# A change to a kernel

A Trainium2 kernel in Tile. Each change is traced through the code before it is run; then its result is given, and at the end why.

## The inputs

From the reference program:

~~~python
D_MODEL = 2048
BATCH = 1
SEQ = 256
DEPTH = 2
N_MIXERS = 2
NORM_EPS = 1e-6
SSD_EXPAND = 2
SSD_D_INNER = SSD_EXPAND * D_MODEL
SSD_HEAD_DIM = 64
SSD_N_HEADS = SSD_D_INNER // SSD_HEAD_DIM
SSD_N_GROUPS = 8
SSD_HEADS_PER_GROUP = SSD_N_HEADS // SSD_N_GROUPS
SSD_D_STATE = 128
SSD_CONV_WIDTH = 4
SSD_CHUNK = 128
SSD_CONV_DIM = SSD_D_INNER + 2 * SSD_N_GROUPS * SSD_D_STATE
SSD_IN_DIM = SSD_D_INNER + SSD_CONV_DIM + SSD_N_HEADS
DA_N_HEADS = 16
DA_HEAD_DIM = D_MODEL // DA_N_HEADS // 2
DA_V_DIM = 2 * DA_HEAD_DIM
Q_BLOCK = 128
D_FF = -(-8 * D_MODEL // (3 * 256)) * 256
kernel_name = "hybrid_ssd_diffattn_sandwich"
_drawn_inputs = setup_inputs
def setup_inputs(seed: int = 0) -> dict:
    key = jax.random.key(seed)
    ks = jax.random.split(key, 24)
    n_ssd = (DEPTH + 1) // 2
    n_att = DEPTH // 2
    f32 = jnp.float32
    def nrm(k, shape, scale):
        return jax.random.normal(k, shape, f32) * scale
    def gain(k, shape):
        return 1.0 + 0.02 * jax.random.normal(k, shape, f32)
    dt = jnp.exp(jax.random.uniform(ks[12], (n_ssd, SSD_N_HEADS), f32)
                 * (math.log(0.1) - math.log(0.001)) + math.log(0.001))
    return {
        "x": jax.random.normal(ks[0], (BATCH, SEQ, D_MODEL), f32),
        "norm_mix_pre": gain(ks[1], (DEPTH, D_MODEL)),
        "norm_mix_post": gain(ks[2], (DEPTH, D_MODEL)),
        "norm_ffn_pre": gain(ks[3], (DEPTH, D_MODEL)),
        "norm_ffn_post": gain(ks[4], (DEPTH, D_MODEL)),
        "ffn_w_gate": nrm(ks[5], (DEPTH, D_MODEL, D_FF), D_MODEL ** -0.5),
        "ffn_w_up": nrm(ks[6], (DEPTH, D_MODEL, D_FF), D_MODEL ** -0.5),
        "ffn_w_down": nrm(ks[7], (DEPTH, D_FF, D_MODEL), D_FF ** -0.5),
        "ssd_w_in": nrm(ks[8], (n_ssd, D_MODEL, SSD_IN_DIM), D_MODEL ** -0.5),
        "ssd_conv_w": nrm(ks[9], (n_ssd, SSD_CONV_WIDTH, SSD_CONV_DIM), SSD_CONV_WIDTH ** -0.5),
        "ssd_conv_b": nrm(ks[10], (n_ssd, SSD_CONV_DIM), 0.02),
        "ssd_dt_bias": dt + jnp.log(-jnp.expm1(-dt)),
        "ssd_a_log": jnp.log(jax.random.uniform(ks[11], (n_ssd, SSD_N_HEADS), f32, 1.0, 16.0)),
        "ssd_d": gain(ks[13], (n_ssd, SSD_N_HEADS)),
        "ssd_norm": gain(ks[14], (n_ssd, SSD_D_INNER)),
        "ssd_w_out": nrm(ks[15], (n_ssd, SSD_D_INNER, D_MODEL), SSD_D_INNER ** -0.5),
        "da_w_qkv": nrm(ks[16], (n_att, D_MODEL, 3 * D_MODEL), D_MODEL ** -0.5),
        "da_lambda_q1": nrm(ks[17], (n_att, DA_HEAD_DIM), 0.1),
        "da_lambda_k1": nrm(ks[18], (n_att, DA_HEAD_DIM), 0.1),
        "da_lambda_q2": nrm(ks[19], (n_att, DA_HEAD_DIM), 0.1),
        "da_lambda_k2": nrm(ks[20], (n_att, DA_HEAD_DIM), 0.1),
        "da_subln": gain(ks[21], (n_att, DA_V_DIM)),
        "da_w_out": nrm(ks[22], (n_att, D_MODEL, D_MODEL), D_MODEL ** -0.5),
    }
def setup_inputs(seed=0):
    import zlib
    import numpy as np
    out = dict(_drawn_inputs(seed))
    spreads = {}
    factors = {'norm_ffn_post': 3.293,
     'ssd_d': 10.078,
     'da_lambda_k1': 11.421,
     'da_lambda_q2': 4.13,
     'da_lambda_k2': 6.134,
     'da_subln': 40.672}
    for name, (base, spread) in spreads.items():
        noise = np.random.default_rng([zlib.crc32(name.encode()), seed]).standard_normal(out[name].shape)
        drawn = base * np.exp(spread * noise) if base else spread * noise
        out[name] = __import__('jax').numpy.asarray(drawn.astype(out[name].dtype))
    for name, factor in factors.items():
        out[name] = (out[name] * factor).astype(out[name].dtype)
    return out
~~~

## The kernel

This version passes the check below. Parts that the changes do not touch are left out, as marked.

~~~python
import math
from collections import deque
from contextlib import ExitStack
import concourse.bass as bass
import concourse.tile as tile
from concourse import mybir
from concourse._compat import with_exitstack
from concourse.masks import make_causal_mask, make_identity, make_upper_triangular
F32 = mybir.dt.float32
F32R = mybir.dt.float32r
AF = mybir.ActivationFunctionType
ALU = mybir.AluOpType
AX = mybir.AxisListType
P = 128
S = 256
NT = 2
D = 2048
KD = D // P
DI = 4096
NH = 64
FF = 5632
NFC = FF // 512
EPS = 1e-6
LAMBDA_INIT = 0.8 - 0.6 * math.exp(-0.3)
NEG = -1e30
WARM = 15
LAG = 4
LAG2 = 2
SEVEN = (2, 4, 6)
SEVEN_G = (2, 3, 4, 6)
SEVEN_F = (3, 2, 4, 6)
PARTS = [((10, 0, 1), (20, 0, 21, 1, 2, 3), {0: (21, 2), 2: (0, 21, 2)}),
# ... lines 33 to 35 left out
def trunk_kernel(ctx, tc, x_rows, x_cols, vec_cols, vec64, post_rows, lam_rows,
# ... lines 37 to 39 left out
    PSUM = bass.MemoryType.PSUM
    const = ctx.enter_context(tc.tile_pool(name="const", bufs=1))
    small = ctx.enter_context(tc.tile_pool(name="small", bufs=2))
    gapp = ctx.enter_context(tc.tile_pool(name="gapp", bufs=1))
    gap1 = gapp.tile([P, 8], F32, name="gap1")
    nc.gpsimd.memset(gap1, 0.0)
    mpool = ctx.enter_context(tc.tile_pool(name="mpool", bufs=2))
    actp = ctx.enter_context(tc.tile_pool(name="actp", bufs=8))
    rawp = ctx.enter_context(tc.tile_pool(name="rawp", bufs=3))
    ssd_ctx = ExitStack()
    hlA = ssd_ctx.enter_context(tc.tile_pool(name="hlA", bufs=4))
    accp = ctx.enter_context(tc.tile_pool(name="accp", bufs=4, space=PSUM))
    auxp = ctx.enter_context(tc.tile_pool(name="auxp", bufs=4, space=PSUM))
    dramp = ctx.enter_context(tc.tile_pool(name="dramp", bufs=1, space=bass.MemoryType.DRAM))
    def aux(name):
        return auxp.tile([P, 512], F32, tag="aux", name=name)
    ident = const.tile([P, P], F32, name="ident")
    make_identity(nc, ident)
    cols = const.tile([P, vec_cols.shape[1]], F32, name="cols")
    nc.scalar.dma_start(cols, vec_cols)
    o = 0
    def take(n):
        nonlocal o
        o += n
        return cols[:, o - n:o]
# ... lines 65 to 70 left out
    mhalf = const.tile([P, 1], F32, name="mhalf")
    nc.vector.memset(mhalf, -0.5)
    table = const.tile([P, 1], F32, name="table")
    nc.scalar.activation(table, mhalf, AF.Exp)
    def rstd_of(ss, n, name, eps=EPS):
        w = ss.shape[1]
        ms = small.tile([P, w], F32, tag=f"ms{w}", name=f"ms_{name}", bufs=4)
        nc.vector.tensor_scalar(ms, ss, 1.0 / n, eps, op0=ALU.mult, op1=ALU.add)
        r = small.tile([P, w], F32, tag=f"rs{w}", name=f"rs_{name}", bufs=6)
        e = mhalf if w == 1 else mhalf.to_broadcast([P, w])
        nc.gpsimd.tensor_tensor(r, ms, e, op=ALU.pow)
        return r
    gap0 = const.tile([P, 88], F32, name="gap0")
    nc.gpsimd.memset(gap0, 0.0)
    xT = [const.tile([P, 4, 2, S], F32R, name=f"xT{n}") for n in range(4)]
    xT_hi, xT_lo = [x[:, :, 0] for x in xT], [x[:, :, 1] for x in xT]
    def x_stat(kt, t):
        sl = slice(t * P, (t + 1) * P)
        return xT_hi[kt // 4][:, kt % 4, sl], xT_lo[kt // 4][:, kt % 4, sl]
# ... lines 90 to 93 left out
    def raw_tile():
        deep[1] += 1
        if deep[0] and deep[1] % 5 in (1, 3):
            return mpool.tile([P, 4, 512], F32, tag="m", name="rawm")
        return rawp.tile([P, 4, 512], F32, tag="raw", name="raw")
    def load(src):
        raw = rawp.tile([P, 4, 512], F32, tag="raw", name="raw")
        nc.sync.dma_start(raw, src)
        return raw
    def prep(raw, scale=None):
# ... lines 104 to 106 left out
        hi = hl[0].tile([P, w, 512], F32R, tag="hi", name=f"hi{i}")
        lo = hl[0].tile([P, w, 512], F32R, tag="lo", name=f"lo{i}")
# ... lines 109 to 117 left out
    def halves(src, scale=None, raw=None):
        raw = load(src) if raw is None else raw
        w = hl[1]
        for e in range(0, 4, w):
            hi, lo = prep(raw[:, e:e + w], scale and scale[e:e + w])
            for k in range(0, w, 2):
                yield hi[:, k:k + 2], lo[:, k:k + 2]
    deferred = []
    step_no = [0]
    def later(k, fn):
        at = step_no[0] + k
        i = len(deferred)
        while i and deferred[i - 1][0] > at:
            i -= 1
        deferred.insert(i, (at, fn))
    def tick():
        step_no[0] += 1
        while deferred and deferred[0][0] <= step_no[0]:
            deferred.pop(0)[1]()
    def lookup(dct, key):
        while key not in dct:
            deferred.pop(0)[1]()
        return dct[key]
    def flush(keep=0):
        while len(pending) > keep:
            pending.popleft()()
    def mv(blocks, stat, evac, lag, scale=None, loaded=(), cut=False):
        acc = {}
        last = 2 * len(blocks) - 1
        def run(i, t, hi, lo):
            if i == 0:
                acc[t] = accp.tile([P, 512], F32, tag="acc", name="acc")
# ... lines 150 to 152 left out
            for cs in (slice(0, 256), slice(256, 512)) if end else (slice(0, 512),):
                if end:
                    acc[t] = accp.tile([P, 512], F32, tag="acc", name="acc")
# ... lines 156 to 165 left out
        for b, src in enumerate(blocks):
            raw = loaded[b] if b < len(loaded) else None
            sc = scale(2 * b) + scale(2 * b + 1) if scale else None
            for i, (hi, lo) in enumerate(halves(src, sc, raw), 2 * b):
                run(i, 0, hi, lo)
                pending.append(lambda i=i, hi=hi, lo=lo: run(i, 1, hi, lo))
                flush(lag)
                tick()
    def mvs(jobs, order, stat, lag):
        acc = {}
        def run(job, i, t, hi, lo):
            blocks, evac = jobs[job]
            last = 2 * len(blocks) - 1
            if i == 0:
                acc[job, t] = accp.tile([P, 512], F32, tag="acc", name="acc")
            for j in range(2):
                xh, xl = stat(i, j, t)
                for q, (a, b) in enumerate(((xh, hi), (xh, lo), (xl, hi))):
                    nc.tensor.matmul(acc[job, t], a, b[:, j], start=(i == 0 and j == 0 and q == 0),
                                     stop=(i == last and j == 1 and q == 2))
            if i == last:
                evac(t, acc[job, t])
        for job, b in order:
            for i, (hi, lo) in enumerate(halves(jobs[job][0][b]), 2 * b):
                run(job, i, 0, hi, lo)
                pending.append(lambda job=job, i=i, hi=hi, lo=lo: run(job, i, 1, hi, lo))
                flush(lag)
                tick()
    def ws(blocks, evac):
        flush()
        acc = [accp.tile([P, 512], F32, tag="acc", name="acc") for _ in range(4)]
# ... lines 197 to 210 left out
    def pair(blocks, stat, seven, form, done):
# ... lines 212 to 214 left out
        def mm(k, st, hi, lo, last):
            first = k not in acc
            if first:
                acc[k] = (auxp.tile([P, 512], F32, tag="aux", name="cp") if isinstance(k, str) else
                          accp.tile([P, 512], F32, tag="acc", name="acc"))
            for q, (a, b) in enumerate(((st[0], hi), (st[0], lo), (st[1], hi))):
                nc.tensor.matmul(acc[k], a, b, start=first and q == 0, stop=last and q == 2)
        ss = {}
        for kp, src in enumerate(blocks):
# ... lines 224 to 226 left out
            if kp in seven:
                nc.gpsimd.dma_start(raw[:, 0:1], src[0][:, 1:2], accum_op=ALU.add)
            if kp not in seven:
                hi, lo = prep(raw)
                for t in range(NT):
                    for c, e in ((0, 2), (1, 0)):
                        for j in range(2):
                            mm((t, c), stat(kp, j, t), hi[:, e + j], lo[:, e + j], kp == end and j == 1)
                        if kp == end:
                            done(t, c, acc[(t, c)], ss)
                    tick()
                continue
            last = kp == seven[-1]
            hi, lo = prep(raw[:, 1:4])
            sh = hl[0].tile([P, 4, 512], F32R, tag="hi", name=f"sh{seq[0]}")
            sl = hl[0].tile([P, 4, 512], F32R, tag="lo", name=f"sl{seq[0]}")
            nc.vector.tensor_tensor(raw[:, 2], raw[:, 2], raw[:, 0], op=ALU.add)
            nc.scalar.copy(sh[:, 0], raw[:, 0])
            nc.scalar.copy(sh[:, 2], raw[:, 2])
            nc.vector.tensor_tensor(raw[:, 1], raw[:, 2], raw[:, 1], op=ALU.subtract)
            nc.scalar.copy(sh[:, 1], raw[:, 1])
            nc.vector.tensor_tensor(raw[:, 3], raw[:, 3], raw[:, 2], op=ALU.add)
            nc.scalar.copy(sh[:, 3], raw[:, 3])
            nc.vector.tensor_tensor(sl[:, 0:3], raw[:, 0:3], sh[:, 0:3].bitcast(F32), op=ALU.subtract)
            nc.vector.tensor_tensor(sl[:, 3], raw[:, 3], sh[:, 3].bitcast(F32), op=ALU.subtract)
            mm("p1", stat(kp, 0, 0), hi[:, 1], lo[:, 1], last)
            mm((0, 0), stat(kp, 1, 0), hi[:, 2], lo[:, 2], False)
            mm((0, 1), form(kp, 3), hi[:, 0], lo[:, 0], False)
            tick()
            mm("p6", form(kp, 2), sh[:, 2], sl[:, 2], last)
            mm("p5", form(kp, 1), sh[:, 1], sl[:, 1], last)
            mm("p7", form(kp, 0), sh[:, 0], sl[:, 0], last)
            mm((1, 0), stat(kp, 1, 1), sh[:, 3], sl[:, 3], False)
            tick()
            if last:
                s1, u, w, x = (t512(n) for n in ("s1", "su", "sw", "sx"))
                nc.scalar.copy(s1, acc["p1"])
                nc.vector.tensor_tensor(u, acc["p6"], s1, op=ALU.subtract)
                nc.vector.tensor_tensor(w, acc["p5"], u, op=ALU.add)
                nc.vector.tensor_tensor(u, acc["p7"], u, op=ALU.add)
                nc.vector.tensor_tensor(x, acc["p7"], w, op=ALU.add)
                ss.update({(0, 0): (s1, ALU.add), (0, 1): (w, ALU.add), (1, 0): (u, ALU.subtract), (1, 1): (x, ALU.add)})
    def split(dst_hi, dst_lo, src):
        nc.scalar.copy(dst_hi, src)
        nc.vector.tensor_tensor(dst_lo, src, dst_hi.bitcast(F32), op=ALU.subtract)
    def act_piece(src, name, scale=None):
        pt = aux(f"pt_{name}").rearrange("p (a b) -> p a b", a=4)
        for j in range(4):
            nc.tensor.transpose(pt[:, j], src[:, j * P:(j + 1) * P], ident)
        hi = actp.tile([P, 4, P], F32R, tag="acth", name=f"ah_{name}")
        lo = actp.tile([P, 4, P], F32R, tag="actl", name=f"al_{name}")
        if scale is None:
            split(hi, lo, pt)
        else:
            nc.scalar.activation(hi, pt, AF.Copy, scale=scale)
            nc.vector.scalar_tensor_tensor(lo, pt, scale, hi.bitcast(F32), op0=ALU.mult, op1=ALU.subtract)
        return hi, lo
    def row_sumsq(dst, src, junk):
        nc.scalar.activation(junk, src, AF.Square, accum_out=dst)
    def make_rstd_bc(dst, rs, diag):
        dgs = [diag() for _ in range(NT)]
        for t in range(NT):
            nc.gpsimd.tensor_scalar(dgs[t], ident, rs[t], None, op0=ALU.mult)
        def spread():
            pb = aux("pb")
            for t in range(NT):
                nc.tensor.matmul(pb[:, t * P:(t + 1) * P], ones, dgs[t], start=True, stop=True)
            nc.vector.tensor_copy(dst, pb[:, :S])
        return spread
    ones = const.tile([P, P], F32, name="ones")
    nc.gpsimd.memset(ones, 1.0)
    rstd_bc = const.tile([P, S], F32, name="rstd_bc")
    s4 = ssd_ctx.enter_context(tc.tile_pool(name="s4", bufs=5))
    s2 = ssd_ctx.enter_context(tc.tile_pool(name="s2", bufs=8))
    s1 = ssd_ctx.enter_context(tc.tile_pool(name="s1", bufs=2))
    pw_ = aux("pwarm")
    for _ in range(WARM):
        nc.tensor.matmul(pw_[:, :P], ones, ones, start=True, stop=True)
    z0_raw, xcs, xc_tiles = [], [], []
    for k2 in range(KD // 2):
        if k2 % 4 == 0:
            xc4 = mpool.tile([P, 4, 2, S], F32, tag="m", name="xc")
            xc_tiles.append(xc4)
        xcs.append(xc4[:, k2 % 4])
        nc.sync.dma_start(xcs[k2], x_cols[:, 2 * k2:2 * k2 + 2])
        if k2 < 6:
            if k2 % 2 == 0:
                z0_raw.append(rawp.tile([P, 4, 512], F32, tag="raw", name="raw"))
            ks = slice(k2 % 2 * 2, k2 % 2 * 2 + 2)
            nc.sync.dma_start(z0_raw[-1][:, ks], w_zxbc[0, k2 // 2][:, ks])
    x_made = set()
    def x_first(kt):
        if kt in x_made:
            return
        x_made.add(kt)
        xc = xcs[kt // 2][:, kt % 2]
        sc = pre_cols[0][:, kt:kt + 1]
        h = xT_hi[kt // 4][:, kt % 4]
        nc.scalar.activation(h, xc, AF.Copy, scale=sc)
        nc.vector.scalar_tensor_tensor(xT_lo[kt // 4][:, kt % 4], xc, sc, h.bitcast(F32),
                                       op0=ALU.mult, op1=ALU.subtract)
    def x_first_stat(i, j, t):
        x_first(2 * i + j)
        return x_stat(2 * i + j, t)
    dts = {}
    def dt_load():
        dts["raw"] = rawp.tile([P, KD, NH], F32, tag="raw", name="dtraw")
        nc.sync.dma_start(dts["raw"], w_dt)
    def dt_split():
        dts["hi"] = hlA.tile([P, KD, NH], F32R, tag="hi", name="dthi")
        dts["lo"] = hlA.tile([P, KD, NH], F32R, tag="lo", name="dtlo")
        split(dts["hi"], dts["lo"], dts["raw"])
    def dt_product():
        pdt = dts["p"] = accp.tile([P, 512], F32, tag="acc", name="pdt")
        for kt in range(KD):
            xh, xl = xT_hi[kt // 4][:, kt % 4], xT_lo[kt // 4][:, kt % 4]
            for q, (w, xx) in enumerate(((dts["hi"], xh), (dts["hi"], xl), (dts["lo"], xh))):
                nc.tensor.matmul(pdt[:NH, :S], w[:, kt], xx, start=(kt == 0 and q == 0),
                                 stop=(kt == KD - 1 and q == 2))
    rs0, rh0 = [], []
    def squares(e):
        q = xc_tiles[e].rearrange("p a e s -> p (a e s)")
        for k in (0, 1024):
            nc.scalar.activation(q[:, k:k + 1024], q[:, k:k + 1024], AF.Square)
        for w in (1024, 512):
            nc.vector.tensor_tensor(q[:, :w], q[:, :w], q[:, w:2 * w], op=ALU.add)
        return q
    def row_stats():
        for kt in range(KD):
            x_first(kt)
        qa, qb = sq[0], squares(1)
        nc.vector.tensor_tensor(qa[:, :512], qa[:, :512], qb[:, :512], op=ALU.add)
        nc.vector.tensor_tensor(qa[:, :S], qa[:, :S], qa[:, S:2 * S], op=ALU.add)
        pss = aux("pss")
        for t in range(NT):
            nc.tensor.matmul(pss[:, t:t + 1], qa[:, t * P:(t + 1) * P], ones[:, :1], start=True, stop=True)
        for t in range(NT):
            rs0.append(rstd_of(pss[:, t:t + 1], D, f"in{t}"))
            r = const.tile([P, 1], F32, name=f"rh0_{t}")
            nc.vector.tensor_scalar(r, rs0[t], 0.5, None, op0=ALU.mult)
            rh0.append(r)
    sq = []
    cwh = s1.tile([P, 48, 4], F32, tag="cwh", name="cwh", bufs=1)
    cbh = s1.tile([P, 48], F32, tag="cbh", name="cbh", bufs=1)
    def halve():
        nc.vector.tensor_scalar(cwh, conv_w, 0.5, None, op0=ALU.mult)
        nc.vector.tensor_scalar(cbh, conv_b, 0.5, None, op0=ALU.mult)
    tri = s1.tile([P, P], F32, tag="tri", name="tri", bufs=1)
    make_upper_triangular(nc, tri, 1.0, diag=True)
    v64 = s1.tile([NH, 2], F32, tag="v64", name="v64", bufs=1)
    nc.scalar.dma_start(v64, vec64)
    def ht(tag, name):
        return s1.tile([NH, S], F32, tag=tag, name=name, bufs=1)
    dt_tok = s1.tile([P, 2, NH], F32, tag="dt_tok", name="dt_tok", bufs=1)
    ac_tok = s1.tile([P, 2, NH], F32, tag="ac_tok", name="ac_tok", bufs=1)
    ex_tok = s1.tile([P, 2, NH], F32, tag="ex_tok", name="ex_tok", bufs=1)
    acum_d = dramp.tile([NH, S], F32, name="acum_d")
    dtr, ta, tb, tcx = ht("dtr", "dtr"), ht("ta", "ta"), ht("tb", "tb"), ht("tc", "tcx")
    def dt_chain():
        nc.vector.tensor_tensor(dtr, dts["p"][:NH, :S], rstd_bc[:NH], op=ALU.mult)
        nc.vector.tensor_scalar(dtr, dtr, v64[:, 0:1], None, op0=ALU.add)
        nc.vector.scalar_tensor_tensor(ta, dtr, -1.0, dtr, op0=ALU.mult, op1=ALU.max)
        nc.scalar.activation(ta, ta, AF.Exp, scale=-1.0)
        nc.vector.tensor_scalar(tb, ta, 2.0, None, op0=ALU.add)
        nc.vector.reciprocal(tb, tb)
        nc.vector.tensor_tensor(ta, ta, tb, op=ALU.mult)
        nc.vector.tensor_tensor(tb, ta, ta, op=ALU.mult)
        nc.vector.tensor_scalar(tcx, tb, 1.0 / 17, 1.0 / 15, op0=ALU.mult, op1=ALU.add)
        for k in (13, 11, 9, 7, 5, 3, 1):
            nc.vector.tensor_tensor(tcx, tcx, tb, op=ALU.mult)
            nc.vector.tensor_scalar(tcx, tcx, 1.0 / k, None, op0=ALU.add)
        nc.vector.tensor_tensor(tcx, tcx, ta, op=ALU.mult)
        nc.vector.tensor_scalar(dtr, dtr, 0.0, None, op0=ALU.max)
        nc.vector.scalar_tensor_tensor(dtr, tcx, 2.0, dtr, op0=ALU.mult, op1=ALU.add)
        aexp = s1.tile([NH, 1], F32, tag="aexp", name="aexp", bufs=1)
        nc.scalar.activation(aexp, v64[:, 1:2], AF.Exp)
        nc.vector.tensor_scalar(ta, dtr, aexp, -1.0, op0=ALU.mult, op1=ALU.mult)
        onesh = s1.tile([NH, P], F32, tag="onesh", name="onesh", bufs=1)
        nc.gpsimd.memset(onesh, 1.0)
        for c in range(2):
            cs = slice(c * P, (c + 1) * P)
            nc.vector.tensor_tensor_scan(tb[:, cs], onesh, ta[:, cs], 0.0, op0=ALU.mult, op1=ALU.add)
        nc.scalar.activation(tcx[:, :P], tb[:, :P], AF.Exp, scale=-1.0, bias=tb[:, P - 1:P])
        nc.scalar.activation(tcx[:, P:], tb[:, P:], AF.Exp)
        nc.sync.dma_start(acum_d, tb)
    def dt_token():
        pq = aux("pdt_tok")
        for k, (src, dst) in enumerate(((dtr, dt_tok), (tb, ac_tok), (tcx, ex_tok))):
            for c in range(2):
                sl = slice((k * 2 + c) * NH, (k * 2 + c + 1) * NH)
                nc.tensor.transpose(pq[:, sl], src[:, c * P:(c + 1) * P], ident[:NH, :NH])
        for k, dst in enumerate((dt_tok, ac_tok, ex_tok)):
            nc.vector.tensor_copy(dst, pq[:, k * 2 * NH:(k + 1) * 2 * NH].rearrange("p (c h) -> p c h", c=2))
    def conv_silu(ps, ch, dst):
        v = s1.tile([P, S], F32, tag="v", name="v", bufs=2)
        nc.scalar.activation(v, ps, AF.Identity, scale=cwh[:, ch, 3:4], bias=cbh[:, ch:ch + 1])
        for k in range(3):
            nc.vector.scalar_tensor_tensor(v[:, 3 - k:], ps[:, :S - 3 + k], cwh[:, ch, k:k + 1], v[:, 3 - k:],
                                           op0=ALU.mult, op1=ALU.add)
        th = s1.tile([P, S], F32, tag="th", name="th", bufs=2)
        nc.scalar.activation(th, v, AF.Tanh)
        nc.vector.scalar_tensor_tensor(dst, th, 1.0, v, op0=ALU.add, op1=ALU.mult)
    def conv_chunk(blocks, ch0, dst, then=None):
        xs, lows = {}, {}
        def conv():
            for ct in range(4):
                x = xs[ct]
                nc.vector.tensor_tensor(x, x, lows[ct], op=ALU.add)
                nc.vector.tensor_tensor(x, x, rstd_bc, op=ALU.mult)
                conv_silu(x, ch0 + ct, x)
        def evac(ct, ps, pl):
            if ct % 2 == 0:
                tk = s1.tile([P, 2, S], F32, tag="tk", name="tk")
                lows.update({ct + e: tk[:, e] for e in range(2)})
            xs[ct] = dst(ct)
            nc.scalar.copy(xs[ct], ps)
            nc.scalar.copy(lows[ct], pl)
            if ct == 3:
                later(1, conv)
                if then:
                    then()
        ws(blocks, evac)
    bT, cT = {}, {}
    def bc_chunk(which, half):
        def dst(ct):
            g = half * 4 + ct
            d = (bT, cT)[which][g] = s1.tile([P, S], F32, tag="bc", name="bc", bufs=8)
            return d
        conv_chunk([w_zxbc[16 + 2 * which + half, k] for k in range(4)], 32 + 8 * which + 4 * half, dst)
    ssd_act = {}
    def decay_load(g, c):
        mt = s4.tile([P, 8, P], F32, tag="s4", name="mt")
        nc.sync.dma_start(mt, acum_d[g * 8:g * 8 + 8, c * P:(c + 1) * P].partition_broadcast(P))
        return mt
    def decay(g, c, mt, cbm):
        for h in range(8):
            nc.scalar.activation(mt[:, h], mt[:, h], AF.Relu, scale=-1.0,
                                 bias=ac_tok[:, c, g * 8 + h:g * 8 + h + 1])
        nc.scalar.activation(mt, mt, AF.Exp, scale=-1.0)
        nc.vector.tensor_tensor(mt, mt, cbm[:, c].unsqueeze(1).to_broadcast([P, 8, P]), op=ALU.mult)
    def products_cb(g, st):
        pcb = aux("pcb")[:, :3 * P].rearrange("p (k q) -> p k q", k=3)
        nc.tensor.matmul(pcb[:, 0:2], bT[g][:, :P], cT[g], start=True, stop=True)
        nc.tensor.matmul(pcb[:, 2], bT[g][:, P:], cT[g][:, P:], start=True, stop=True)
        st["cbm"] = s1.tile([P, 2, P], F32, tag="cbm", name="cbm", bufs=1)
        nc.vector.tensor_tensor(st["cbm"], pcb[:, 0:3:2], tri.unsqueeze(1).to_broadcast([P, 2, P]), op=ALU.mult)
        st["cb"] = s1.tile([P, P], F32, tag="dg", name="cbx")
        nc.scalar.copy(st["cb"], pcb[:, 1])
    zs, ys, gated = {}, {}, {}
    def z_chunk(g, stat=lambda i, j, t: x_stat(2 * i + j, t), loaded=()):
        def z_evac(t, ps):
            z = zs[(t, g)] = s2.tile([P, 512], F32, tag="zs", name="zs", bufs=2)
            th = s2.tile([P, 512], F32, tag="t2", name="zth")
            nc.scalar.activation(th, ps, AF.Tanh, scale=rh0[t])
            nc.vector.scalar_tensor_tensor(z, th, 1.0, ps, op0=ALU.add, op1=ALU.mult)
            gate_group(g, t)
        mv([w_zxbc[g, k] for k in range(4)], stat, z_evac, 1, loaded=loaded)
    def x_chunk(g):
        st, mts = {}, {}
        def dst(ct):
            if ct == 0:
                st["x"] = s4.tile([P, 4, S], F32, tag="s4", name="xg")
            return st["x"][:, ct]
        later(4, lambda: mts.update({c: decay_load(g, c) for c in range(2)}))
        later(6, lambda: products_cb(g, st))
        for c in range(2):
            later(6 + c, lambda c=c: decay(g, c, mts[c], st["cbm"]))
        conv_chunk([w_zxbc[8 + g, k] for k in range(4)], g * 4, dst, lambda: scan_group(g, st, mts))
    def scan_group(g, st, mts):
        h8 = slice(g * 8, g * 8 + 8)
        xd = {}
        def tokens(c):
            xg = st["x"]
            px = aux("px")
            for j in range(4):
                nc.tensor.transpose(px[:, j * P:(j + 1) * P], xg[:, j, c * P:(c + 1) * P], ident)
            px3 = px.rearrange("p (h d) -> p h d", h=8)
            xdt = xd[c] = s2.tile([P, 8, 64], F32, tag="t2", name="xdt")
            nc.vector.tensor_tensor(xdt, px3, dt_tok[:, c, h8].unsqueeze(2).to_broadcast([P, 8, 64]), op=ALU.mult)
        def exb(c):
            return ex_tok[:, c, h8].unsqueeze(2).to_broadcast([P, 8, 64])
        def diag(c):
            py = st[("py", c)] = aux("py").rearrange("p (a l) -> p a l", a=4)
            for a in range(4):
                for e in range(2):
                    nc.tensor.matmul(py[e * 64:(e + 1) * 64, a], xd[c][:, 2 * a + e], mts[c][:, 2 * a + e],
                                     start=True, stop=True)
        def skip(c):
            xg, py = st["x"], st[("py", c)]
            yT = st[("yT", c)] = s2.tile([P, 4, P], F32, tag="t2", name="yT")
            for a in range(4):
                nc.vector.scalar_tensor_tensor(yT[:, a], xg[:, a, c * P:(c + 1) * P], dsk[:, g * 4 + a:g * 4 + a + 1],
                                               py[:, a], op0=ALU.mult, op1=ALU.add)
        def turn(c):
            pt = aux("pyt")
            for a in range(4):
                nc.tensor.transpose(pt[:, a * P:(a + 1) * P], st[("yT", c)][:, a], ident)
            y = s2.tile([P, 8, 64], F32, tag="t2", name="y")
            pt3 = pt.rearrange("p (h d) -> p h d", h=8)
            if c == 0:
                nc.scalar.copy(y, pt3)
            else:
                nc.vector.tensor_tensor(y, st["o"], pt3, op=ALU.add)
            ys[(c, g)] = y
            gate_group(g, c)
        def carry():
            nc.gpsimd.tensor_tensor(xd[0], xd[0], exb(0), op=ALU.mult)
        def off():
            pyo = aux("pyo")
            nc.tensor.matmul(pyo, st["cb"], xd[0].rearrange("p h d -> p (h d)"), start=True, stop=True)
            yo = st["o"] = s2.tile([P, 8, 64], F32, tag="t2", name="yo")
            nc.vector.tensor_tensor(yo, pyo.rearrange("p (h d) -> p h d", h=8), exb(1), op=ALU.mult)
        later(6, lambda: (tokens(0), tokens(1)))
        later(7, lambda: (diag(0), diag(1), skip(0), carry()))
        later(8, lambda: skip(1))
        later(10, lambda: (off(), turn(0), turn(1)))
    def gate_group(g, t):
        if (t, g) not in zs or (t, g) not in ys:
# ... lines 545 to 548 left out
        ss = small.tile([P, 1], F32, tag="ss1", name="ssg", bufs=3)
# ... lines 550 to 553 left out
        if t == NT - 1:
            later(5, lambda: ssd_act.update({(u, g): act_piece(gated[(u, g)], f"s{g}_{u}") for u in range(NT)}))
    m = {}
    def m_tile(t):
        mt = mpool.tile([P, 4, 512], F32, tag="m", name="m")
        for n in range(4):
            m[(t, n)] = mt[:, n]
        return mt
    xres, xr_of = {}, {}
    rstd = {}
    def norm_chain(t, ss4, last_mw, step, final, t512):
# ... lines 565 to 568 left out
            for cs in (slice(0, 256), slice(256, 512)) if final and n == 3 else (slice(0, 512),):
                nc.vector.scalar_tensor_tensor(xt[:, cs], mw[:, cs], rn, xt[:, cs], op0=ALU.mult, op1=ALU.add)
                if final:
                    (nc.scalar if n % 2 and not cs.start else nc.sync).dma_start(
                        out[t * P:(t + 1) * P, n * 512 + cs.start:n * 512 + cs.stop], xt[:, cs])
            if final:
                continue
            pt = aux("ptx")
            for j in range(4):
                nc.tensor.transpose(pt[:, j * P:(j + 1) * P], xt[:, j * P:(j + 1) * P], ident)
            for j in range(4):
                sl = slice(t * P, (t + 1) * P)
                sc = pre_cols[step + 1][:, 4 * n + j:4 * n + j + 1]
                pj = pt[:, j * P:(j + 1) * P]
                nc.scalar.activation(xT_hi[n][:, j, sl], pj, AF.Copy, scale=sc)
                nc.vector.scalar_tensor_tensor(xT_lo[n][:, j, sl], pj, sc, xT_hi[n][:, j, sl].bitcast(F32),
                                               op0=ALU.mult, op1=ALU.subtract)
        def stats():
            st = small.tile([P, 4], F32, tag="ss4", name="ss_x", bufs=3)
            for n in range(4):
                row_sumsq(st[:, n:n + 1], xres[(t, n)], t512("junk"))
            s1_ = small.tile([P, 1], F32, tag="ss1", name="ssx", bufs=3)
            nc.vector.tensor_reduce(s1_, st, axis=AX.X, op=ALU.add)
            rstd[(step, t)] = rstd_of(s1_, D, f"pre{step}_{t}")
        if not final:
            later(5, stats)
    def out_proj(w, first, last, acts, kgs, step, final, lag, t512, pw, scale=None, ns=range(4), two={}, forms=None, md=None, mid=None,
                 weave=False):
        def sums(t, n):
            mt = m[(t, n)]
            row_sumsq(ss4[t][:, n:n + 1], mt, t512("junk"))
            dst = t512("mw") if n == 3 else mt
            (nc.vector if n == 3 else nc.gpsimd).tensor_tensor(dst, mt, pw(n), op=ALU.mult)
            return dst
        up = sorted(kgs)
        def stat(kg, j, t):
            hi, lo = lookup(acts, (t, kg // 2))
            return hi[:, kg % 2 * 2 + j], lo[:, kg % 2 * 2 + j]
        def up_stat(i, j, t):
            return stat(up[i], j, t)
        def row(t, e):
            if t not in ss4:
                ss4[t] = small.tile([P, 4], F32, tag="ss4", name="ss_m", bufs=3)
            if e not in summed[t]:
                summed[t].add(e)
                return sums(t, e)
        ss4 = {}
        summed = {t: set() for t in range(NT)}
        if last:
            pw(0)
            if two:
                pw(1)
        for n, seven in two.items():
            def done(t, c, ps, ss, n=n):
                y, op = ss[(t, c)]
                k = (t, n + 1 - c)
                nc.vector.tensor_tensor(y, ps, y, op=op)
                dst = None if last else md[t][:, (n + 1 - c) * 512:(n + 2 - c) * 512]
                if last:
                    nc.vector.tensor_tensor(m[k], m[k], y, op=ALU.add)
                elif first:
                    nc.sync.dma_start(dst, y)
                else:
                    nc.gpsimd.dma_start(dst, y, accum_op=ALU.add)
            pair([[w[n + e, kg // 2][:, kg % 2 * 2:kg % 2 * 2 + 2] for e in range(2)] for kg in kgs],
                 lambda i, j, t: stat(kgs[i], j, t), [kgs.index(kg) for kg in seven], lambda i, f: form_of(lookup(forms, kgs[i]), f), done)
            if last:
                for e in (0, 1):
                    later(4 + e, lambda e=n + e: [row(t, e) for t in range(NT)])
        if mid:
            mid()
        woven = []
        for n in ns:
            if last:
                if n == 2 and 0 not in ns:
                    later(6, lambda: pw(2))
                else:
                    pw(n)
            def halfway(t, ps, cs):
                mt = m[(t, 3)]
                nc.vector.tensor_tensor(mt[:, cs], mt[:, cs], ps[:, cs], op=ALU.add)
                if cs.start == 0:
                    last_mw.append(t512("mw"))
                    sa = small.tile([P, 1], F32, tag="ss1", name="ssh", bufs=3)
                else:
                    sa = ss4[t][:, 3:4]
                row_sumsq(sa, mt[:, cs], t512("junk")[:, cs])
                if cs.start == 0:
                    nc.vector.scalar_tensor_tensor(ss4[t][:, 0:1], sa, 1.0 / D, ss4[t][:, 0:1], op0=ALU.mult, op1=ALU.add)
                nc.vector.tensor_tensor(last_mw[0][:, cs], mt[:, cs], pw(3)[:, cs], op=ALU.mult)
                if cs.start:
                    norm_chain(t, ss4[t], last_mw[0], step, final, t512)
            last_mw = []
            def evac(t, ps, cs=None, n=n):
                if cs is not None:
                    return halfway(t, ps, cs)
                if final and n == 3 and t == 1:
                    nc.vector.tensor_tensor(m[(t, n)], m[(t, n)], ps, op=ALU.add)
                    return
                if first:
                    if n == 0:
                        m_tile(t)
                    nc.scalar.copy(m[(t, n)], ps)
                else:
                    nc.vector.tensor_tensor(m[(t, n)], m[(t, n)], ps, op=ALU.add)
                if not last:
                    return
                for e in range(n):
                    row(t, e)
                dst = row(t, n)
                if n == 2:
                    p3 = small.tile([P, 1], F32, tag="ss1", name="p3", bufs=3)
                    nc.vector.tensor_reduce(p3, ss4[t][:, 0:3], axis=AX.X, op=ALU.add)
                    nc.vector.tensor_scalar(ss4[t][:, 0:1], p3, 1.0 / D, EPS, op0=ALU.mult, op1=ALU.add)
                if n == 3:
                    norm_chain(t, ss4[t], dst, step, final, t512)
            if weave and n < 2:
                woven.append(([w[n, kg // 2] for kg in up[::2]], evac))
                if n:
                    mvs(woven, [(0, 0), (0, 1), (0, 2), (1, 0), (1, 1), (1, 2), (0, 3), (1, 3)], up_stat, lag)
                continue
            mv([w[n, kg // 2] for kg in up[::2]], up_stat, evac, LAG if last and n == 3 else lag,
               (lambda i: [scale[:, 2 * up[i] + j:2 * up[i] + j + 1] for j in range(2)]) if scale is not None else None,
               cut=final and n == 3)
    for half in range(2):
        if half == 0:
            later(2, dt_load)
            later(5, dt_split)
            later(6, lambda: sq.append(squares(0)))
            later(7, halve)
            later(7, row_stats)
            later(8, dt_product)
            later(8, lambda: later(1, make_rstd_bc(rstd_bc, rs0, lambda: s1.tile([P, P], F32, tag="dg", name="dg"))))
            later(10, dt_chain)
            later(15, dt_token)
            z_chunk(0, x_first_stat, z0_raw)
        bc_chunk(0, half)
        bc_chunk(1, half)
        for g in range(half * 4, half * 4 + 4, 2):
            x_chunk(g)
            x_chunk(g + 1)
            if g > 0:
                z_chunk(g)
            z_chunk(g + 1)
        if half == 0:
            out_proj(w_so, True, False, ssd_act, list(range(8)), 0, False, 1, None, None, ssd_norm)
    out_proj(w_so, False, False, ssd_act, list(range(8, 16)), 0, False, 1, None, None, ssd_norm, ns=range(0, 1))
    flush()
    ssd_ctx.close()
    postp = ctx.enter_context(tc.tile_pool(name="postp", bufs=1))
    t5 = ctx.enter_context(tc.tile_pool(name="t5", bufs=8))
    hlB = ctx.enter_context(tc.tile_pool(name="hlB", bufs=4))
    def t512(name, shape=(P, 512)):
        return t5.tile(list(shape), F32, tag="t512", name=name)
    def load_post(ix):
        def get(n):
            if n not in w:
                w[n] = t512("wpost") if n % 2 else postp.tile([P, 512], F32, tag="post", name="wpost")
                nc.sync.dma_start(w[n], post_rows[ix, n * 512:(n + 1) * 512].partition_broadcast(P))
            return w[n]
        w = {}
        return get
    def xr_tile(name, shape=(P, 2, 512), dtype=F32):
        return postp.tile(list(shape), dtype, tag="xr", name=name, bufs=4)
    def make_form(dct, key, sums, t512, keep=None):
        xf = t512("xf", (P, 2, NT, P))
        f = t512("f", (P, 4, P))
        sums(key, xf)
        b = xf.rearrange("p j t q -> p (j t) q")
        nc.vector.tensor_tensor(f[:, 0:2], xf[:, 0, 1:2].to_broadcast([P, 2, P]), b[:, 0:4:3], op=ALU.subtract)
        nc.vector.tensor_tensor(f[:, 2], xf[:, 0, 0], f[:, 1], op=ALU.subtract)
        nc.vector.tensor_tensor(f[:, 3], xf[:, 1, 0], f[:, 2], op=ALU.subtract)
        ff = dct[key] = xr_tile("ff", (P, 4, 2, P), F32R)
        split(ff[:, :, 0], ff[:, :, 1], f)
        if keep:
            nc.sync.dma_start(keep, ff.rearrange("p f h q -> p (f h q)").bitcast(F32))
    def form_of(ff, f):
        return ff[:, f, 0], ff[:, f, 1]
    def fetch_x(src):
        for t in range(NT):
            for h in range(2):
                xt = xr_tile("x")
                nc.sync.dma_start(xt, src(t, h))
                xr_of[(t, h)] = xt
                for e in range(2):
                    xres[(t, 2 * h + e)] = xt[:, e]
    fetch_x(lambda t, h: x_rows[t, :, h * 1024:(h + 1) * 1024].rearrange("p (e k) -> p e k", e=2))
    hl[:] = [hlB, 4]
    out_proj(w_so, False, True, ssd_act, list(range(8, 16)), 0, False, LAG2, t512, load_post(0), ssd_norm, ns=range(1, 4))
    def u_stat(i, j, t):
        return x_stat(2 * i + j, t)
    xr_d = [[dramp.tile([P, 1024], F32, name=f"xr_d{t}{h}") for h in range(2)] for t in range(NT)]
    def ffn(wg, wu, wd, step, final):
        acts, gt, forms, keep, dforms = {}, {}, {}, {}, {}
        def rs(t):
            return lookup(rstd, (step - 1, t))
        def g_evac(t, ps):
            gt[(t, 10)] = t512("g")
            nc.scalar.activation(gt[(t, 10)], ps, AF.Silu, scale=rs(t))
        def u_evac(t, ps):
            g = gt[(t, 10)]
            nc.vector.scalar_tensor_tensor(g, ps, rs(t), g, op0=ALU.mult, op1=ALU.mult)
            acts[(t, 10)] = act_piece(g, f"f{step}_10_{t}")
        def kp_stat(kp, j, t):
            return x_stat(2 * kp + j, t)
        def kg_stat(kg, j, t):
            hi, lo = lookup(acts, (t, kg // 2))
            return hi[:, kg % 2 * 2 + j], lo[:, kg % 2 * 2 + j]
        def kp_sums(kp, xf):
            x = xT[kp // 2][:, kp % 2 * 2:kp % 2 * 2 + 2].bitcast(F32)
            nc.vector.tensor_tensor(xf.rearrange("p j t q -> p j (t q)"), x[:, :, 0], x[:, :, 1], op=ALU.add)
        def kg_sums(kg, xf):
            for t in range(NT):
                hi, lo = (a[:, kg % 2 * 2:kg % 2 * 2 + 2].bitcast(F32) for a in lookup(acts, (t, kg // 2)))
                nc.vector.tensor_tensor(xf[:, :, t], hi, lo, op=ALU.add)
        def form(kp, f):
            return form_of(lookup(forms, kp), f)
        def g_done(p):
            def done(t, c, ps, ss):
                g, op = ss[(t, c)]
                gt[(t, 2 * p + 1 - c)] = g
                nc.vector.tensor_tensor(g, ps, g, op=op)
                nc.scalar.activation(g, g, AF.Silu, scale=rs(t))
            return done
        def u_done(p):
            def done(t, c, ps, ss):
                ch = 2 * p + 1 - c
                g = gt[(t, ch)]
                y, op = ss[(t, c)]
                nc.vector.tensor_tensor(y, ps, y, op=op)
                nc.vector.scalar_tensor_tensor(g, y, rs(t), g, op0=ALU.mult, op1=ALU.mult)
                def piece():
                    acts[(t, ch)] = act_piece(g, f"f{step}_{ch}_{t}")
                later(3, piece)
            return done
        def twos(w, c):
            return [[w[c + e, kp // 2, :, kp % 2 * 2:kp % 2 * 2 + 2] for e in range(2)] for kp in range(8)]
        mv([wg[10, k] for k in range(4)], u_stat, g_evac, LAG)
        for t in range(NT):
            rs(t)
            for h in range(2):
                nc.sync.dma_start(xr_d[t][h].rearrange("p (e k) -> p e k", e=2), xr_of[(t, h)])
        for k, kp in enumerate(SEVEN_F):
            keep[kp] = dramp.tile([P, 8 * P], F32, name=f"form{step}_{kp}")
            later(1 + 3 * k, lambda kp=kp: make_form(forms, kp, kp_sums, t512, keep[kp]))
        mv([wu[10, k] for k in range(4)], u_stat, u_evac, LAG2)
        def form_later(k, kg):
            later(k, lambda: make_form(dforms, kg, kg_sums, t512))
        md = [dramp.tile([P, D], F32, name=f"md{step}_{t}") for t in range(NT)]
        deep[0] = True
        for pi, (part, kgs, two) in enumerate(PARTS):
            if pi:
                def reload(kp):
                    forms[kp] = xr_tile("ff", (P, 4, 2, P), F32R)
                    nc.gpsimd.dma_start(forms[kp].rearrange("p f h q -> p (f h q)"), keep[kp])
                forms.clear()
                for k, kp in zip((0, 0, 1, 5), SEVEN_F):
                    if k:
                        later(k, lambda kp=kp: reload(kp))
                    else:
                        reload(kp)
            for c in part:
# ... lines 831 to 845 left out
            else:
                deep[0] = False
                later(4, lambda: [nc.sync.dma_start(m_tile(t).rearrange("p n c -> p (n c)"), md[t])
                                  for t in range(NT)])
                out_proj(wd, False, True, acts, kgs, step, final, LAG2, t512, load_post(step), ns=range(2, 4),
                         two=two, forms=dforms,
                         mid=lambda: fetch_x(lambda t, h: xr_d[t][h].rearrange("p (e k) -> p e k", e=2)))
    ffn(w_g0, w_u0, w_d0, 1, False)
    causal = t512("causal", (P, P))
    make_causal_mask(nc, causal, NEG)
    lsum = const.tile([P, 2], F32, name="lsum")
    neglam = const.tile([P, 1], F32, name="neglam")
    def lam():
        lamv = t512("lamv", (P, 4, 64))
        nc.scalar.dma_start(lamv, lam_rows.partition_broadcast(P))
        for e in range(2):
            nc.vector.tensor_tensor(lamv[:, 2 * e], lamv[:, 2 * e], lamv[:, 2 * e + 1], op=ALU.mult)
            nc.vector.tensor_reduce(lsum[:, e:e + 1], lamv[:, 2 * e], axis=AX.X, op=ALU.add)
        nc.scalar.activation(lsum, lsum, AF.Exp)
        nc.vector.tensor_tensor(neglam, lsum[:, 1:2], lsum[:, 0:1], op=ALU.subtract)
        nc.vector.tensor_scalar(neglam, neglam, -LAMBDA_INIT, None, op0=ALU.add)
    later(14, lam)
    subc = const.tile([P, 1], F32, name="subc")
# ... lines 869 to 871 left out
    def attention_group(hg):
        v = {}
        def v_evac(t, ps):
            if t == 0:
                vt = mpool.tile([P, 4, 512], F32, tag="m", name="v")
                v.update({e: vt[:, e] for e in range(NT)})
            nc.scalar.activation(v[t], ps, AF.Copy, scale=lookup(rstd, (1, t)))
        mv([w_qkv[8 + hg, k] for k in range(4)], u_stat, v_evac, LAG2 if hg else LAG)
        flush()
        if hg == 0:
            make_rstd_bc(rstd_bc, [lookup(rstd, (1, t)) for t in range(NT)], lambda: t512("dg", (P, P)))()
            for t in range(NT):
                qsc.append(const.tile([P, 1], F32, name=f"qsc{t}"))
                nc.vector.tensor_scalar(qsc[t], rstd[(1, t)], 0.125, None, op0=ALU.mult)
        qk = {}
        def qk_evac(which, ct, ps, pl):
            if ct % 2 == 0:
                qk[(which, ct // 2)] = actp.tile([P, 2, S], F32, tag=("acth", "actl")[which], name="qk")
            dst = qk[(which, ct // 2)][:, ct % 2]
            nc.scalar.copy(dst, pl)
            nc.vector.tensor_tensor(dst, dst, ps, op=ALU.add)
            if which:
                nc.vector.tensor_tensor(dst, dst, rstd_bc, op=ALU.mult)
        for which in range(2):
            ws([w_qkv[4 * which + hg, k] for k in range(4)],
               lambda ct, ps, pl, which=which: qk_evac(which, ct, ps, pl))
        prT, es, eps_s = {}, {}, {}
        def scores(t, hps):
            nk, ts, nh = t + 1, slice(t * P, (t + 1) * P), 2 * len(hps)
            banks = [aux(f"sc{c}") if t else accp.tile([P, 512], F32, tag="acc", name=f"sc{c}") for c in range(2)]
            sc = [b[:, :nh * nk * P].rearrange("p (h k) -> p h k", h=nh) for b in banks]
            for h in range(nh):
                qT, kT = qk[(0, hps[h // 2])], qk[(1, hps[h // 2])]
                for c in range(2):
                    cp = slice(c * 64, (c + 1) * 64)
                    nc.tensor.matmul(sc[c][:, h], qT[cp, h % 2, ts], kT[cp, h % 2, :nk * P], start=True, stop=True)
            return t, hps, sc
        def softmax(t, hps, sc):
            nk, ts, nh = t + 1, slice(t * P, (t + 1) * P), 2 * len(hps)
            mx = small.tile([P, 2, 4], F32, tag="mx", name="mx", bufs=4)[:, :, :nh]
            sm = small.tile([P, 2, 4], F32, tag="sm", name="sm", bufs=4)[:, :, :nh]
# ... lines 913 to 922 left out
            rs = small.tile([P, 4], F32, tag="rsm", name="rsm", bufs=4)[:, :nh]
# ... lines 924 to 928 left out
            if t not in eps_s:
                eps_s[t] = small.tile([P, 4], F32, tag="eps", name="eps", bufs=4)
# ... lines 931 to 934 left out
        def turn(t, hps):
            nk, nh = t + 1, 2 * len(hps)
            pp = aux("pp").rearrange("p (h b q) -> p h b q", h=nh, b=nk)
            for h in range(nh):
                for kb in range(nk):
                    nc.tensor.transpose(pp[:, h, kb], es[(t, hps[h // 2])][:, h % 2, kb * P:(kb + 1) * P], ident)
            pr = t512("prT", (P, nh, nk, P))
            nc.scalar.copy(pr, pp)
            for k, hp in enumerate(hps):
                prT[(t, hp)] = pr[:, 2 * k:2 * k + 2]
        def weigh(t):
# ... lines 946 to 954 left out
            ss = small.tile([P, 4], F32, tag="sso", name="sso", bufs=2)
            nc.vector.tensor_reduce(ss, ob, axis=AX.X, op=ALU.add)
            nc.vector.scalar_tensor_tensor(ss, ss, 1.0 / P, eps_s[t], op0=ALU.mult, op1=ALU.add)
            ro = small.tile([P, 4], F32, tag="rs4", name="ro", bufs=6)
# ... lines 959 to 961 left out
        def piece(t):
            att[(t, hg)] = act_piece(es[t].rearrange("p h d -> p (h d)"), f"o{hg}_{t}", scale=subc)
        def all_scores():
            b = scores(1, (0,))
            a = scores(0, (0, 1))
            c = scores(1, (1,))
            for x in (a, b, c):
                softmax(*x)
        k = hg < 3
        later(2 + k, all_scores)
        later(9 + k, lambda: (turn(0, (0, 1)), turn(1, (0,)), turn(1, (1,))))
        later(10 + k, lambda: (weigh(0), weigh(1)))
        later(12 + k, lambda: (piece(0), piece(1)))
    for hg in range(4):
        attention_group(hg)
# ... lines 977 to 979 left out
def _pack(w):
    k, n = w.shape
    return w.reshape(k // 512, 4, P, n // 512, 512).transpose(3, 0, 2, 1, 4)
def _cols(v):
    v = v.reshape(v.shape[0] // P, P, -1).transpose(1, 0, 2)
    return v.reshape(P, -1)
# ... lines 986 to 1010 left out
def kernel(**inputs):
# ... lines 1012 to 1018 left out
    for name, v in _layout(_np, {k: _np.asarray(v) for k, v in inputs.items()}).items():
        v = _np.ascontiguousarray(v)
        arrays[f"in_{name}_dram"] = v
        args.append(nc.dram_tensor(f"in_{name}_dram", v.shape, _mybir.dt.from_np(v.dtype), kind="ExternalInput").ap())
    args.append(nc.dram_tensor("out_0_dram", (S, D), _mybir.dt.float32, kind="ExternalOutput").ap())
# ... lines 1024 to 1028 left out
~~~

## The check

Each version is built for the chip and then run in the instruction-level simulator with its race detector on. The run must end, and the outputs must be finite and agree with the reference within bounds. A version can fail by a data race, a semaphore race, a deadlock, NaN or inf, wrong values, a read of memory that it has not written, or a refusal by the build. The simulator fills memory that was never written with NaN and refuses most reads of bytes that still belong to an earlier tile. Tile gives a tile its slot at its first write; tiles of one tag take their slots in the order in which the code first writes them, while other ready work may be reordered; a deadlock over slots is found when the kernel is built. The race detector takes semaphore waits and drains, with what follows from them, as order. Queue order serves between TensorE's matmuls and transposes, except in the row-tile case below; on another engine it does not order a compute instruction's write after an earlier compute instruction's read, whatever the distance. It also counts as data races, when nothing orders them, two engines on one PSUM bank and 32-partition quadrant, reads included; two matmuls from different row tiles of one tiling mode into one bank and quadrant; and two Pool instructions in which different Q7 cores both read or both write the same 16 partitions, the cores being counted from each operand's start partition. A wait on an engine's compute instruction covers its earlier compute instructions. Most reads of SBUF or PSUM bytes last written under another tensor's name are refused, padding included.

## Change 1, to the kernel above

~~~diff
--- before.py
+++ after.py
@@ -696,8 +696,7 @@
             later(5, dt_split)
             later(6, lambda: sq.append(squares(0)))
             later(7, halve)
-            later(7, row_stats)
-            later(8, dt_product)
+            later(7, lambda: (dt_product(), row_stats()))
             later(8, lambda: later(1, make_rstd_bc(rstd_bc, rs0, lambda: s1.tile([P, P], F32, tag="dg", name="dg"))))
             later(10, dt_chain)
             later(15, dt_token)
~~~

### Trace

1. The diff has one hunk, in the `half == 0` setup. Two deferred entries, `later(7, row_stats)` and `later(8, dt_product)`, become one entry at 7 that runs `dt_product()` and then `row_stats()`. Touched: the reads of `xT_hi`/`xT_lo` (const tiles `xT0`..`xT3`), `dts["hi"]`/`dts["lo"]` (tag "hi"/"lo" of `hlA`), the PSUM tile `pdt` (tag "acc", 4 slots), and for `row_stats` the `xc` tiles and `pss`. No shape or pool changes.

2. When does the entry fire? `later` stores `step_no[0] + k` with `step_no` 0, so it fires when `tick` brings the counter to 7. Equal keys keep insertion order, since the search stops at `deferred[i - 1][0] > at` being false. At 7 the order is `halve`, then the lambda. Nothing before this point calls `lookup`, the only other routine printed that pops deferred entries.

3. Which trip of `mv` is that? `z_chunk(0, x_first_stat, z0_raw)` passes 4 blocks. `halves` yields two pairs per block whether `w` is 2 or 4, so i runs 0..7, each followed by one `tick()`. Trip i=0 ends at step 1, trip i=3 at step 4, trip i=6 at step 7, trip i=7 at step 8. The lambda therefore runs after `run(6, 0, ...)` and before `run(7, 0, ...)`.

4. Are the weights ready? `dt_load` fires at 2 and `dt_split` at 5, writing `dts["hi"]` and `dts["lo"]` in full through `split`. `dt_product` at 7 finds both keys and both tiles written. This question closes on `later(5, dt_split)`.

5. Is the activation ready? The writers of `xT` at this stage are in `x_first(kt)`: `nc.scalar.activation(h, xc, AF.Copy, scale=sc)` for the high part and the `scalar_tensor_tensor` for the low part. It is called by `x_first_stat(i, j, t)` with kt = 2i+j, and by the loop `for kt in range(KD): x_first(kt)` at the head of `row_stats`. Trip 0 makes kt 0 and 1; trip 3 makes 6 and 7; trip 6 makes 12 and 13. The lagged `run(5, 1)` asks only for 10 and 11. Part of `mv`'s `run` is left out, but the stat it is given reaches only kt of its own i. At step 7, `x_made` is {0..13}.

6. What does `dt_product` read? Its loop is `for kt in range(KD)` with `xT_hi[kt // 4][:, kt % 4]`, and it does not call `x_first`. First trip kt=0: `xT0` slot 0, written. Middle trip kt=8: `xT2` slot 0, written at i=4. Last trips kt=14 and 15: `xT3` slots 2 and 3, which no traced instruction has written. Previously `row_stats` ran at 7 and filled 14 and 15 before `dt_product` at 8. Now its `x_first` loop comes immediately after the product's matmuls.

7. Could Tile move the writes of kt 14 and 15 ahead of those matmuls? Dependencies come from access history in traced order. The writes are traced after the reads, so they become write-after-read successors and are held behind the matmuls. Reordering of ready work cannot cure it.

8. What lies in those bytes? `xT3` is a `const` tile with `bufs=1` and its own name; it has its slot from the writes of kt 12 and 13, so the tile itself is live. Per partition, slots 2 and 3 hold 2 × 2 × 256 × 4 = 4096 bytes, never written. The matmul at kt=14, q=0 takes them as moving operand `xx`. The simulator's fill there is NaN, so `pdt[:NH, :S]` would turn NaN and pass on through `dt_chain` into `dtr` and the scan.

9. Is PSUM affected? At step 7 the two z accumulators are live and `pdt` takes a third of the 4 "acc" slots. Before the change it was also the third, since `acc[0]` and `acc[1]` were first written at i=0. `pdt` is still released by `dt_chain` at 10, so no new slot cycle shows.

10. Does `row_stats` suffer from running second? `sq[0]` comes from `squares(0)` at step 6, over kt 0..7, all made by then. `squares(1)` overwrites `xc_tiles[1]` after the `x_first` loop covers kt 8..15. It takes nothing from `dt_product`, so this half stays sound, and `rs0` is filled before step 8 needs it.

11. Weighing: one fault, certain on every schedule. The dt product reads `xT3` for kt 14 and 15 before anyone writes them. The read of unwritten SBUF is the first event, and NaN in `pdt` is its consequence. The forecast is failure as a read of memory never written, with NaN reporting as the nearest alternative.

Verdict before the run: it reads memory that it has not written, or goes out of bounds (chance of passing: 3 in 100).

### Result

The version read memory that it had not written, or went out of bounds.

~~~text
RuntimeError: Attempt to read data for sbuf tensor xT3_102 (id: 15) accessed memory that's uninitialized
~~~

## Trying a fix

Step 6 found it: `xT3_102` in the message is `xT3`, whose slots for kt 14 and 15 are unwritten when `dt_product()` reads them. A repair must trace `x_first` before those matmuls; inside the product's loop it keeps the new order.

~~~diff
--- before.py
+++ after.py
@@ -340,4 +340,5 @@
         pdt = dts["p"] = accp.tile([P, 512], F32, tag="acc", name="pdt")
         for kt in range(KD):
+            x_first(kt)
             xh, xl = xT_hi[kt // 4][:, kt % 4], xT_lo[kt // 4][:, kt % 4]
             for q, (w, xx) in enumerate(((dts["hi"], xh), (dts["hi"], xl), (dts["lo"], xh))):
~~~

The writes of kt 14 and 15 are now traced before their matmuls, so Tile makes the matmuls wait. `x_made` turns the later calls in `row_stats` and trip 7 into no-ops, and `squares(1)` still follows all sixteen. `pdt` stays the third "acc" tile, before `ws` begins, and `rs0` is filled before step 8. No tile or byte is added. The remaining risk is a slot order among left-out lines, which looks small. Chance of passing: 95 in 100.

The patched version passed the check.

The run confirms the patch: the unwritten read is gone, and no slot deadlock or second fault showed in the left-out lines. It was not run on a chip. The patch cures the fault and keeps the change whole, with `dt_product()` still ahead of `row_stats()` in the entry at 7. The added order is what the data needs: the matmuls of kt 14 and 15 wait for their own columns. The printed code shows no other place to mend.

## Why change 1 failed

The rule that decides the case is that no matmul may read operand bytes that nothing has written yet. It comes from the check; the order of writes and reads comes from the code. Before the change, `later(7, row_stats)` filled the last two of the sixteen columns ahead of `later(8, dt_product)`.

On a chip (not run) the matmuls would take whatever those SBUF bytes held, so the dt product would lose the true terms of two of sixteen k-tiles: real harm.

The trace in hindsight. The forecast was right, and for the right cause. Steps 5 and 6 decided it and hold: 14 columns made by step 7, against 16 read. Step 7 of the trace rightly ruled out a rescue by reordering. Step 5 touched the partly omitted `run` of `mv`, but rested on the printed `x_first_stat`. Step 9 is inexact if its i=0 means the trip: with lag 1 the call `run(0, 1, ...)` stays pending through trip 0, so `acc[1]` is first written in trip 1. That is still before the counter reaches 7, and `pdt` is the third "acc" tile all the same. The result settles that the unwritten read is refused before the NaN spread sketched in step 8 is reported. The trace named no second fault, and the patched version showed none.

To carry over. When a deferred consumer is moved ahead of a routine that also finishes filling its operand lazily, count which indices have been written at that exact tick against the full range the consumer loops over.
